# A change to a kernel

A Trainium2 kernel in raw Bass. Each change is traced through the code before it is run; then its result is given, and at the end why.

## The inputs

From the reference program:

~~~python
D_MODEL = 1024
BATCH = 1
SEQ = 256
DEPTH = 1
D_FF = 2816
A_HEADS = 8
A_HEAD_DIM = 64
A_WIDTH = A_HEADS * A_HEAD_DIM
MOBA_BLOCK = 256
MOBA_TOPK = 3
Q_CHUNK = 64
G_GROUPS = 8
G_CHUNK = 128
G_WIDTH = 512
G_GROUP_DIM = G_WIDTH // G_GROUPS
IN_WIDTH = 3 * A_WIDTH + 2 * G_WIDTH
N_BRANCHES = 2
EPS = 1e-6
N_META = 16
NORM_EPS = 1e-6
HG_HEADS = 8
HG_DK = D_MODEL // HG_HEADS
HG_DV = D_MODEL // HG_HEADS
HG_WIDTH = HG_HEADS * HG_DK
HG_CHUNK = 16
MLA_HEADS = 8
QK_NOPE = 128
QK_ROPE = 64
V_HEAD = 128
Q_LORA = 256
KV_LORA = 256
ROPE_THETA = 10000.0
ATTN_BLOCK = 128
FFN_HIDDEN = ((8 * D_MODEL + 3 * 256 - 1) // (3 * 256)) * 256
IN_SIZES = (HG_WIDTH, HG_WIDTH, HG_WIDTH, HG_WIDTH,
            Q_LORA, KV_LORA, QK_ROPE,
            D_MODEL, D_MODEL)
IN_COLS = sum(IN_SIZES)
_drawn_inputs = setup_inputs
def setup_inputs(seed=0):
    out = dict(first_inputs(seed))
    for name, value in second_inputs(seed + 1).items():
        if name != "x":
            out[name + "_2"] = value
    return out
def setup_inputs(seed=0):
    import zlib
    import numpy as np
    out = dict(_drawn_inputs(seed))
    spreads = {}
    factors = {'gmlp_ln_g': 6.617,
     'gmlp_ln_b': 8.0,
     'b_gate': 8.0,
     'b_gate_2': 8.0,
     'lb_logits_2': 16.969,
     'hg_norm_g_2': 26.184,
     'q_a_norm_g_2': 8.0,
     'kv_a_norm_g_2': 8.0,
     'mix_post_g_2': 3.463,
     'ffn_pre_g_2': 3.474,
     'ffn_post_g_2': 16.215}
    for name, (base, spread) in spreads.items():
        noise = np.random.default_rng([zlib.crc32(name.encode()), seed]).standard_normal(out[name].shape)
        drawn = base * np.exp(spread * noise) if base else spread * noise
        out[name] = __import__('jax').numpy.asarray(drawn.astype(out[name].dtype))
    for name, factor in factors.items():
        out[name] = (out[name] * factor).astype(out[name].dtype)
    return out
~~~

## The kernel

This version passes the check below. Parts that the changes do not touch are left out, as marked.

~~~python
from contextlib import ExitStack
import numpy as np
import concourse.bass as bass
from concourse import mybir
F32 = mybir.dt.float32
F32R = mybir.dt.float32r
ALU = mybir.AluOpType
ACT = mybir.ActivationFunctionType
AX_X = mybir.AxisListType.X
P = 128
D = 1024
DC = D // P
SEQ = 256
META = 16
L2 = SEQ + META
# ... lines 16 to 20 left out
NT = SEQ // P
EPS = 1e-6
AH, AD = 8, 64
AW = AH * AD
GG, GC, GW = 8, 128, 512
GD = GW // GG
HH, HC = 8, 16
NOPE, ROPE, VH = 128, 64, 128
# ... lines 29 to 42 left out
VEC = {}
# ... lines 44 to 57 left out
    row = np.arange(P)
# ... lines 59 to 78 left out
""".split()
SEMS2 = """
# ... lines 81 to 87 stand in the diff
    ctx = ExitStack()
    with ctx:
        def sb(name, shape, dt):
            return ctx.enter_context(nc.sbuf_tensor(name, shape, dt))
# ... lines 92 to 95 left out
        ps = ctx.enter_context(nc.psum_tensor("ps", [P, 8, 512], F32))
# ... lines 97 to 103 left out
        a_hi = sb("a_hi", [P, DC, SEQ], F32R)
        a_lo = sb("a_lo", [P, DC, SEQ], F32R)
        h = sb("h", [P, DC, SEQ], F32)
        sq = sb("sq", [P, DC, SEQ], F32)
        ar = sb("ar", [P, 17408], F32)
        tab = sb("tab", [P, TAB], F32)
        ident = sb("ident", [P, P], F32)
        vec = sb("vec", [P, NVEC], F32)
        gfp = sb("gfp", [P, DC], F32)
# ... lines 113 to 119 stand in the diff
        rcol = sb("rcol", [P, 2, 8], F32)
        mask = tab[:, T_MASK:T_MASK + L2]
        lvl = tab[:, T_LVL:].bitcast(mybir.dt.int32).rearrange("p (l t) -> p l t", t=P // 2)
        def view(at, *dims):
            n = int(np.prod(dims))
            v = ar[:, at:at + n]
            if len(dims) == 1:
                return v
            names = "abcd"[:len(dims)]
            return v.rearrange("p (" + " ".join(names) + ") -> p " + " ".join(names),
                               **dict(zip(names, dims)))
# ... lines 131 to 143 left out
        qT, kT = view(2048, 4, SEQ), view(3072, 4, SEQ)
        V1 = view(4096, NT, AW)
        uT = view(5120, 4, SEQ)
        vg = view(6144, NT, GW)
        gates = view(7168, 16, SEQ)
        S1 = view(11264, 4, 384)
        pT1 = view(12800, 4, 384)
        wsT = view(15360, GG, GC)
        gbias = view(16384, 4, GC)
        ln_g, ln_b = view(14336, GW), view(14848, GW)
        tA, tB = view(0, 1024), view(1024, 1024)
        tC, tD = view(11264, 1024), view(12288, 1024)
        meta = sb("meta", [P, 2, DC, META], F32)
# ... lines 157 to 171 stand in the diff
        K0 = P + META
        sq_flat = sq[:].rearrange("p c t -> p (c t)")
# ... lines 174 to 204 left out
        def up(n, it, per=6):
# ... lines 206 to 209 left out
        def mixer1_act(act, split_hi, input_hi):
# ... lines 211 to 219 left out
            def copy_probs(g):
                for o in range(4):
                    act.wait_ge(s["p1_T"], 4 * g + o + 1)
                    nc.scalar.copy(pT1[:, o, :], ps[:, 4 + o, 0:384]).then_inc(s["p1_copied"], 1)
            def attn_hi(g):
                act.wait_ge(s["pv1_mm"], g + 1)
                nc.scalar.activation(a_hi[:, 2 * g:2 * g + 2, :].rearrange("p c t -> p (c t)"), ps[:, 4, :],
                                     ACT.Copy).then_inc(s["attn_hi"], 1)
            for i in range(26):
                if i == 21:
                    for half in range(2):
                        act.wait_ge(s["merged1b"], half + 1)
                        nc.scalar.activation(x_hi[:, 4 + 2 * half:6 + 2 * half, X0:], pair(tC[:, 512 * half:512 * half + 512]),
                                             ACT.Copy).then_inc(s["m_hi"], 1)
# ... lines 234 to 236 left out
                if i == 19:
                    act.wait_ge(s["merged1"], 1)
                    nc.scalar.activation(x_hi[:, 0:4, X0:], tA.rearrange("p (c t) -> p c t", c=4), ACT.Copy).then_inc(s["m_hi"], 1)
# ... lines 240 to 247 left out
                if i == 10:
# ... lines 249 to 254 left out
                    nc.scalar.activation(small[:, 58:60], small[:, 49:57:4], ACT.Sqrt, bias=eps[:]).then_inc(s["std_ready"], 1)
# ... lines 256 to 261 left out
                if i == 15:
                    act.wait_ge(s["gm_ready"], 1)
                    nc.scalar.activation(a_hi[:, 4:8, :], tA.rearrange("p (c t) -> p c t", c=4), ACT.Copy).then_inc(s["gm_hi"], 1)
                if i == 17:
                    for c in range(16):
                        act.wait_ge(s["evac"], 10 + c // 2 + 1)
                        nc.scalar.activation(gates[:, c, :], gates[:, c, :], ACT.Sigmoid,
                                             bias=vec[:, VEC["b_gate"] + c:VEC["b_gate"] + c + 1]).then_inc(s["gsig_done"], 1)
        def mixer1_dve(dve, split_lo, seq, input_lo, residual, inverse):
# ... lines 271 to 298 left out
            def attn_lo(g):
                dve.wait_ge(s["attn_hi"], g + 1)
                nc.vector.tensor_tensor(a_lo[:, 2 * g:2 * g + 2, :].rearrange("p c t -> p (c t)"), ps[:, 4, :],
                                        a_hi[:, 2 * g:2 * g + 2, :].rearrange("p c t -> p (c t)").bitcast(F32),
                                        ALU.subtract).then_inc(s["attn_lo"], 1)
# ... lines 304 to 309 left out
            def layer_norm_apply():
                dve.wait_ge(s["std_ready"], 4)
                nc.vector.reciprocal(small[:, 60:62], small[:, 58:60]).then_inc(s["rstd_ready"], 1)
                dve.wait_ge(s["rstd_ready"], 4)
                for t in range(NT):
                    nc.vector.tensor_scalar(vg[:, t, :], vg[:, t, :], small[:, 48 + 4 * t:49 + 4 * t], small[:, 60 + t:61 + t],
                                            ALU.subtract, ALU.mult).then_inc(s["vln_ready"], 1)
            def merged_lo(k, c0, c1):
                src = tA if c0 == 0 else tC[:, SEQ * (c0 - 4):SEQ * (c1 - 4)]
                dve.wait_ge(s["m_hi"], k + 1)
                nc.vector.tensor_tensor(x_lo[:, c0:c1, X0:], src.rearrange("p (c t) -> p c t", t=SEQ), x_hi[:, c0:c1, X0:].bitcast(F32),
                                        ALU.subtract).then_inc(s["m_lo"], 1)
# ... lines 322 to 333 left out
            for i in range(26):
# ... lines 335 to 348 left out
                elif i < 22:
# ... lines 350 to 357 left out
                    if i == 21:
                        dve.wait_ge(s["evac"], 21)
                        for half in range(2):
                            v = slice(512 * half, 512 * half + 512)
                            op = nc.vector.tensor_tensor(tD[:, v], y[:, v], gt[:, v], ALU.mult)
                            op.then_inc(s["half_done"] if half == 0 else s["evac"], 1)
# ... lines 364 to 395 left out
                if i == 15:
                    spatial_gate()
                    dve.wait_ge(s["gm_hi"], 1)
                    nc.vector.tensor_tensor(a_lo[:, 4:8, :], tA.rearrange("p (c t) -> p c t", c=4),
                                            a_hi[:, 4:8, :].bitcast(F32), ALU.subtract).then_inc(s["gm_lo"], 1)
        def mixer2_act(act, split_hi, load_table):
            n = N_MIX2
            bg = vec[:, VEC["b_gate_2"]:]
            def pair_hi(p):
                act.wait_ge(s["pv2_mm"], p + 1)
                nc.scalar.activation(a_hi[:, 2 * p:2 * p + 2, :].rearrange("p c t -> p (c t)"), ps[:, 7, :],
                                     ACT.Copy).then_inc(s["mla_hi"], 1)
            for i in range(43):
                if i < 2:
                    src, sqs, dst, g = ((cq, cq_sq, a_hi[:, 0:2, :], "q_a_norm_g_2"), (ckv, ckv_sq, kv_part(a_hi), "kv_a_norm_g_2"))[i]
                    act.wait_ge(s["evac"], E2 + i + 1)
                    nc.scalar.activation(sqs, src, ACT.Square).then_inc(s["csq_done"], 1)
                    for c in range(2):
                        k = VEC[g] + c
                        nc.scalar.activation(dst[:, c, :], src[:, c, :], ACT.Copy, scale=vec[:, k:k + 1]).then_inc(s["ac_hi"], 1)
                if 35 <= i < 39:
                    j = i - 35
                    act.wait_ge(s["merged2"], j + 1)
                    nc.scalar.activation(x_hi[:, 2 * j:2 * j + 2, X0:], pair(mT[:, j % 2, :]), ACT.Copy).then_inc(s["m2_hi"], 1)
# ... lines 420 to 431 left out
                if i in (5, 6):
                    j = i - 5
                    act.wait_ge(s["evac"], E2 + i + 1)
                    for d, r in ((0, 32), (32, 0), (64, 96), (96, 64)):
                        nc.scalar.copy(q_sw[d:d + 32, 2 * j:2 * j + 2, :], q_pe[r:r + 32, 2 * j:2 * j + 2, :]).then_inc(s["swapped"], 1)
                if i == 3:
                    act.wait_ge(s["cmean_mm"], 1)
                    for dst, src in ((r_q, ps[:, 4, 0:SEQ]), (r_kv, ps[:, 5, 0:L2]),
                                     (rcol[:, 0, 2:5], ps[:, 6, 0:6].rearrange("p (t two) -> p t two", two=2)[:, :, 0])):
                        nc.scalar.activation(dst, src, ACT.Sqrt, scale=float(D // QL), bias=eps[:]).then_inc(s["cstd_ready"], 1)
                if i in MLA_PV:
                    pair_hi(MLA_PV[i])
                if i in MLA_S:
                    p = MLA_S[i]
                    for t in range(NT):
                        act.wait_ge(s["s2_biased"], 2 * p + t + 1)
                        for hh in range(2):
                            v = S2[:, hh, K0:] if t else S2[:, hh, 0:K0]
                            k = 2 * t + hh
                            nc.scalar.activation(v, v, ACT.Exp, bias=small[:, 8 + k:9 + k],
                                                 accum_out=small[:, 16 + k:17 + k]).then_inc(s["exp2_done"], 1)
                if i in MLA_T:
# ... lines 454 to 460 stand in the diff
                    nc.scalar.activation(q2[:, 2 * j:2 * j + 2, :], q2[:, 2 * j:2 * j + 2, :], ACT.Silu).then_inc(s["silu2_done"], 1)
                if 11 <= i < 15:
# ... lines 463 to 469 left out
                if i == 18:
                    for c in range(DC):
                        act.wait_ge(s["evac"], E2 + 15 + c // 2 + 1)
# ... lines 473 to 498 stand in the diff
                        nc.scalar.activation(a_hi[:, 4 * b:4 * b + 4, :], q2[:, 4 * b:4 * b + 4, :], ACT.Copy).then_inc(s["o_hi"], 1)
                if i == 34:
                    for c in range(DC):
                        act.wait_ge(s["evac"], E2 + 31 + c // 2 + 1)
                        nc.scalar.activation(gA[:, c, :], gA[:, c, :], ACT.Sigmoid, bias=bg[:, c:c + 1]).then_inc(s["gsiga_done"], 1)
        def mixer2_dve(dve, split_lo, seq, inverse, input_lo):
# ... lines 505 to 510 left out
            def pair_scores(p):
# ... lines 512 to 524 left out
                for t, (v, _, _, nk) in enumerate(parts):
                    dve.wait_ge(s["exp2_done"], 4 * p + 2 * t + 2)
                    r = small[:, 24 + 2 * t:26 + 2 * t]
                    seq(nc.vector.reciprocal(r, small[:, 16 + 2 * t:18 + 2 * t]))
                    nc.vector.tensor_tensor(v, v, r.unsqueeze(2).to_broadcast([P, 2, nk]), ALU.mult).then_inc(s["p2_ready"], 1)
            def pair_lo(p):
                dve.wait_ge(s["mla_hi"], p + 1)
                nc.vector.tensor_tensor(a_lo[:, 2 * p:2 * p + 2, :].rearrange("p c t -> p (c t)"), ps[:, 7, :],
                                        a_hi[:, 2 * p:2 * p + 2, :].rearrange("p c t -> p (c t)").bitcast(F32),
                                        ALU.subtract).then_inc(s["mla_lo"], 1)
            def forget(j):
                dve.wait_ge(s["fsig_done"], j + 1)
                for c in (2 * j, 2 * j + 1):
                    seq(nc.vector.tensor_scalar(f2[:, c, :], f2[:, c, :], lb[:, 5, c:c + 1], lb[:, 4, c:c + 1], ALU.mult, ALU.add))
                nc.vector.tensor_scalar(k2[:, 2 * j:2 * j + 2, :], f2[:, 2 * j:2 * j + 2, :], -1.0, 1.0, ALU.mult,
                                        ALU.add).then_inc(s["f_ready"], 1)
            def level(l):
                size = LEVELS[l]
                dve.wait_ge(s["lvl_mm"], l + 1)
                if size == 0:
                    nc.vector.tensor_tensor(q2, q2, f2[:, :, X0:], ALU.mult).then_inc(s["hg_ready"], 1)
                else:
# ... lines 547 to 555 left out
                    nk = kk.shape[2] // (2 * size)
                    o = kx[:, :, :, 0, :]
                    nc.vector.tensor_tensor(o, o, fk[:, :, :, 1, 0:1].to_broadcast([P, HH, nk, size]), ALU.mult).then_inc(s["dve_chain2"], 1)
                    qv = q2.rearrange("p h (b two s) -> p h b two s", two=2, s=size)[:, :, :, 1, :]
                    nc.vector.tensor_tensor(qv, qv, fx[:, :, :, 0, 0:1].to_broadcast([P, HH, nb, size]), ALU.mult).then_inc(s["dve_chain2"], 1)
# ... lines 561 to 564 left out
                    if l == len(LEVELS) - 1:
                        tot = f2[:, :, X0:X0 + 1].to_broadcast([P, HH, META])
                        nc.vector.tensor_tensor(meta[:, 0], k2[:, :, 0:META], tot, ALU.mult).then_inc(s["hg_ready"], 1)
                    else:
                        nc.vector.tensor_copy(meta[:, 1, 0, 0:1], f2[:, 0, 0:1]).then_inc(s["hg_ready"], 1)
# ... lines 570 to 587 left out
            nc.vector.tensor_scalar(std[:, 1, 0:META], ps[:, 5, 0:META], EPS, None, ALU.add).then_inc(s["m2_summed"], 1)
# ... lines 589 to 591 left out
            for i in range(43):
                if i < 39:
                    dve.wait_ge(s["slab_used"], n + i + 1)
                if i < 2:
# ... lines 596 to 604 left out
                    for c in range(2):
                        dve.wait_ge(s["ac_hi"], 2 * i + c + 1)
                        k = VEC[g] + c
                        nc.vector.scalar_tensor_tensor(out=lo[:, c, :], in0=src[:, c, :], scalar=vec[:, k:k + 1],
                                                       in1=hi[:, c, :].bitcast(F32), op0=ALU.mult, op1=ALU.subtract).then_inc(s["ac_lo"], 1)
                elif i == 2:
                    nc.vector.tensor_tensor(k_pe, ps[:, 7, 0:L2], R2, ALU.mult).then_inc(s["evac"], 1)
                elif i in (3, 4, 9, 10):
                    j = i - 3 if i < 5 else i - 7
                    nc.vector.tensor_tensor(q2[:, 2 * j:2 * j + 2, :], acc(i, SEQ), bc(R2[:, X0:], 2), ALU.mult).then_inc(s["evac"], 1)
                elif i in (5, 6):
                    k, j = 2 * (i % 2), i - 5
                    dve.wait_ge(s["c_ready"], 3)
                    nc.vector.tensor_tensor(qn[:, 4 * j:4 * j + 4, :], ps[:, k:k + 2, :].rearrange("p b (h t) -> p (b h) t", h=2),
                                            bc(r_q, 4), ALU.mult)
# ... lines 620 to 627 stand in the diff
                                                ALU.mult).then_inc(s["kv_left"], 1)
                    nc.vector.tensor_tensor(kn[:, 4 * j:4 * j + 2, :], ps[:, k:k + 2, 0:L2], bc(r_kv, 2), ALU.mult).then_inc(s["evac"], 1)
# ... lines 630 to 635 left out
                elif 19 <= i < 23:
                    j = i - 19
                    nc.vector.tensor_tensor(hiT[:, 2 * j:2 * j + 2, :], acc(i, L2), bc(R2, 2), ALU.mult).then_inc(s["evac"], 1)
# ... lines 639 to 650 left out
                elif 35 <= i < 39:
# ... lines 652 to 661 left out
                    nc.vector.tensor_tensor(x_lo[:, 2 * j:2 * j + 2, X0:], m, x_hi[:, 2 * j:2 * j + 2, X0:].bitcast(F32),
                                            ALU.subtract).then_inc(s["m2_lo"], 1)
                if i == 4:
                    for k, (dst, src) in enumerate(((r_q, r_q), (r_kv, r_kv), (rcol[:, 1, 2:5], rcol[:, 0, 2:5]))):
                        dve.wait_ge(s["cstd_ready"], k + 1)
                        nc.vector.reciprocal(dst, src).then_inc(s["c_ready"], 1)
# ... lines 668 to 683 left out
                if i == 29:
                    for b in range(2):
                        dve.wait_ge(s["o_mm"], 2 * b + 2)
# ... lines 687 to 693 stand in the diff
                    k = VEC["hg_norm_g_2"]
                    for b in range(2):
                        o = q2[:, 4 * b:4 * b + 4, :]
                        seq(nc.vector.tensor_tensor(o, o, ps[:, 4 + 2 * b:6 + 2 * b, :].rearrange("p b (h t) -> p (b h) t", h=2), ALU.mult))
                        nc.vector.scalar_tensor_tensor(out=o, in0=o, scalar=vec[:, k:k + 1], in1=hgs[:, 4 * b:4 * b + 4, :],
                                                       op0=ALU.mult, op1=ALU.mult).then_inc(s["o_final"], 1)
                if i == 31:
                    for b in range(2):
                        dve.wait_ge(s["o_hi"], b + 1)
                        nc.vector.tensor_tensor(a_lo[:, 4 * b:4 * b + 4, :], q2[:, 4 * b:4 * b + 4, :],
                                                a_hi[:, 4 * b:4 * b + 4, :].bitcast(F32), ALU.subtract).then_inc(s["o_lo"], 1)
# ... lines 705 to 729 left out
        def _(sp):
            xs = a["x"][0].rearrange("(i p) d -> p i d", p=P)
            w0 = a["ffn1_w_gate"][0].rearrange("(k p) c -> p k c", p=P)[:, :, 0:256]
            for half in range(2):
                c, k = slice(512 * half, 512 * half + 512), slice(4 * half, 4 * half + 4)
                sp.dma_start(x_tok[:, :, c], xs[:, :, c]).then_inc(s[f"x_loaded{half}"], 16)
# ... lines 736 to 757 left out
            def first_ffn_loads(wg, wu, wd):
# ... lines 759 to 761 left out
                sp.dma_start(meta_tok[0:META, :], a["meta_tokens_2"]).then_inc(s["meta_loaded"], 16)
# ... lines 763 to 807 left out
            sp.wait_ge(s["store_done"], 2 * 16 * NT)
        @block.gpsimd
        def _(pool):
# ... lines 811 to 823 left out
                        seq(last)
                last.then_inc(s["ss_ready"], 1)
# ... lines 826 to 832 stand in the diff
            nc.gpsimd.affine_select(out=ws, in_=ws, compare_op=ALU.is_ge, fill=0.0, base=0,
                                    pattern=[[0, GG], [-1, GC]], channel_multiplier=1).then_inc(s["ws_masked"], 1)
# ... lines 835 to 838 left out
            for half in range(2):
                src = a["gmlp_b_s"].rearrange("l (c two) i -> l two c i", two=2)[:, half]
                nc.gpsimd.dma_start(gbias[64 * half:64 * half + 64], src.partition_broadcast(64)).then_inc(s["gm_loaded"], 16)
# ... lines 842 to 846 left out
            nc.gpsimd.tensor_tensor(vg, vg, ln_b.unsqueeze(1).to_broadcast([P, NT, GW]), ALU.add).then_inc(s["vln_ready"], 1)
# ... lines 848 to 878 left out
            pool.wait_ge(s["mla_lo"], 4)
            nc.gpsimd.memset(AT, 0.0).then_inc(s["at_zero"], 1)
# ... lines 881 to 886 left out
        def _(act):
# ... lines 888 to 891 left out
            act.dma_start(ident[:], id_d).then_inc(s["id_loaded"], 16)
            act.dma_start(vrows[0:NVEC, :], vec_d).then_inc(s["vec_loaded"], 16)
            def split_hi(n, it=None):
# ... lines 895 to 910 left out
                nc.scalar.activation(o, i, ACT.Copy).then_inc(s["hi_ready"], 1)
            def squares(b):
                nc.scalar.activation(sq[:, 2 * b:2 * b + 2, :], h[:, 2 * b:2 * b + 2, :], ACT.Square).then_inc(s["sq_done"], 1)
            def input_hi(dst, g, base, bs=range(4), late=False):
                for b in bs:
                    act.wait_ge(s["h_new"], base + b + 1)
                    for c in (2 * b, 2 * b + 1):
                        nc.scalar.activation(dst[:, c, :], h[:, c, :], ACT.Copy, scale=g[:, c:c + 1]).then_inc(s["xhi_done"], 1)
                    if not late:
                        squares(b)
            def root(mean, src, dst=std[:, 0, X0:], loaded=False):
# ... lines 922 to 924 left out
                nc.scalar.activation(dst, src, ACT.Sqrt, bias=eps[:]).then_inc(s["std_ready"], 1)
# ... lines 926 to 1207 left out
        def _(pe):
# ... lines 1209 to 1264 left out
            def down_slab(f, n, J, last_one=False, it=None):
# ... lines 1266 to 1268 left out
                hh, hl = hidden_part(f, 0, J), hidden_part(f, 1, J)
                order = [(k, m) for m in range(DC) for k in range(2)] if last_one else [(k, m) for k in range(2) for m in range(DC)]
# ... lines 1271 to 1310 left out
            def ffn(f, base, norm, rec):
# ... lines 1312 to 1330 left out
                with pe.Fori(0, (PAIRS - 1) // 2) as it:
                    for b in range(2):
                        J = J0 + 1 + b
# ... lines 1334 to 1350 left out
            def branch_slab(n, c0, banks, nk=4, parts=None):
                slab_ready(n)
                wh, wl = wview(w_hi, n, nk), wview(w_lo, n, nk)
                for c in range(4):
                    o = ps[:, banks + c // 2, SEQ * (c % 2):SEQ * (c % 2) + SEQ]
                    for k in range(nk):
                        last = products(o, wh[:, k, P * c:P * c + P], wl[:, k, P * c:P * c + P],
                                        a_hi[:, c0 + k, :], a_lo[:, c0 + k, :], k == 0, k == nk - 1)
# ... lines 1359 to 1373 stand in the diff
                    for o in range(4):
                        for j in range(3):
                            last = nc.tensor.transpose(ps[:, 4 + o, P * j:P * j + P], S1[:, o, P * j:P * j + P], ident[:])
# ... lines 1377 to 1387 stand in the diff
                    for g in range(GG):
                        for t in range(NT):
# ... lines 1390 to 1435 left out
            def mixer2():
# ... lines 1437 to 1457 left out
                def kv_slab(n, banks, spare, i):
# ... lines 1459 to 1461 left out
                    for j in (1, 0, 2, 3):
                        if i == 8 and j in (0, 2):
                            pe.wait_ge(s["kv_left"], j // 2 + 1)
# ... lines 1465 to 1472 left out
                    for t, bank in zip(TILES, (spare, 6, 7)):
                        for k in range(2):
                            vh, vl = (v[:, k, :].rearrange("p (h c) -> p h c", h=4)[:, :, NOPE:] for v in (wh, wl))
                            o = ps[:, bank, :].rearrange("p (h c) -> p h c", h=4)
                            last = products(o, ch[:, k, t:t + P], cl[:, k, t:t + P], vh, vl, k == 0, k == 1)
# ... lines 1478 to 1487 stand in the diff
                    for hh in range(2):
# ... lines 1489 to 1507 stand in the diff
                        pe.wait_ge(s["f_ready"], 4)
                        pe.wait_ge(s["silu2_done"], 4)
                        pe.wait_ge(s["mla_lo"], 4)
# ... lines 1511 to 1516 left out
                    for hd in range(HH):
                        for t in range(NT):
                            o = ps[:, 4 + hd // 2, SEQ * (hd % 2) + P * t:SEQ * (hd % 2) + P * t + P]
                            q = q2[:, hd, P * t:P * t + P]
                            if size:
                                o, q = (v.rearrange("p (b two s) -> p b two s", two=2, s=size)[:, :, 1, :] for v in (o, q))
                            last = nc.tensor.matmul(o, k2[:, hd, X0 + P * t:X0 + P * t + P], q, start=True, stop=True)
# ... lines 1524 to 1531 stand in the diff
                        for hd in range(HH):
# ... lines 1533 to 1542 stand in the diff
                    pe.wait_ge(s["lvl_done"], 32)
# ... lines 1544 to 1562 stand in the diff
                    nc.tensor.matmul(ps[:, 4, 0:SEQ], ones[:], ss[:, 0, X0:], start=True, stop=True)
                    nc.tensor.matmul(ps[:, 5, 0:L2], ones[:], ss[:, 1, :], start=True, stop=True).then_inc(s["mean_done"], 1)
                first_slabs(n, [[ps[:, 0, 0:SEQ], ps[:, 1, 0:SEQ]], [ps[:, 2, 0:L2], ps[:, 3, 0:L2]]], [xs, xf], 24, means)
                for i in range(2, 43):
                    if 3 <= i < 39:
                        pe.wait_ge(s["evac"], E2 + i - 1)
                    if i == 9:
                        pe.wait_ge(s["kv_left"], 5)
# ... lines 1571 to 1583 left out
                    elif i < 39:
                        if i == 23:
                            pe.wait_ge(s["mla_lo"], 4)
                        if i == 24:
                            pe.wait_ge(s["vm_copied"], 1)
                        if i == 35:
                            pe.wait_ge(s["o_lo"], 2)
# ... lines 1591 to 1614 left out
                        level(LSLOT[i])
                    if i == 23:
# ... lines 1617 to 1642 stand in the diff
                for i in range(NT):
                    last = nc.tensor.matmul(ps[:, 0, P * i:P * i + P], rcol[:, 1, i:i + 1].to_broadcast([P, P]), ident[:], start=True, stop=True)
# ... lines 1645 to 1650 left out
            nc.tensor.transpose(ps[:, 0, 0:NVEC], vrows[0:NVEC, :], ident[0:NVEC, 0:NVEC]).then_inc(s["vec_T"], 1)
# ... lines 1652 to 1703 left out
~~~

## The check

Each version is built for the chip and then run in the instruction-level simulator with its race detector on. The run must end, and the outputs must be finite and agree with the reference within bounds. A version can fail by a data race, a semaphore race, a deadlock, NaN or inf, wrong values, a read of memory that it has not written, or a refusal by the build. The simulator fills memory that was never written with NaN and refuses most reads of bytes that still belong to an earlier tile. The race detector takes semaphore waits and drains, with what follows from them, as order. Queue order serves between TensorE's matmuls and transposes, except in the row-tile case below; on another engine it does not order a compute instruction's write after an earlier compute instruction's read, whatever the distance. It also counts as data races, when nothing orders them, two engines on one PSUM bank and 32-partition quadrant, reads included; two matmuls from different row tiles of one tiling mode into one bank and quadrant; and two Pool instructions in which different Q7 cores both read or both write the same 16 partitions, the cores being counted from each operand's start partition. A wait on an engine's compute instruction covers its earlier compute instructions. Most reads of SBUF or PSUM bytes last written under another tensor's name are refused, padding included.

## Change 1, to the kernel above

~~~diff
--- before.py
+++ after.py
@@ -81,7 +81,7 @@
 sq2_done ss2_ready m2_summed x2_done csq_done css_ready cmean_mm cstd_ready c_ready ac_hi ac_lo kv_left swapped rope_done
 s2_mm s2_masked s2_biased exp2_done p2_ready p2_T p2_copied pv2_mm mla_hi mla_lo
 silu2_done fsig_done f_ready at_zero hg_ready lvl_mm lvl_done vT vm_T v_copied vm_copied cross_mm cross_copied
-am_mm am_copied o_mm o_ready osq_done osum_mm ostd_done orec_ready obc_mm o_final o_hi o_lo
+o_mm o_ready osq_done osum_mm ostd_done orec_ready obc_mm o_final o_hi o_lo
 gsigb_done gsiga_done merged2 m2_hi m2_lo mg_done msq_done mg_scaled spread h_first
 """.split()
 def program(nc, a, vec_d, id_d, tab_d, out):
@@ -113,7 +113,7 @@
         lb = sb("lb", [P, 6, DC], F32)
         ones = sb("ones", [P, P], F32)
         eps = sb("eps", [P, 1], F32)
-        pick = sb("pick", [P, 2 * HH - 1], F32)
+        pick = sb("pick", [P, 63], F32)
         ss = sb("ss", [P, 2, L2], F32)
         std = sb("std", [P, 2, L2], F32)
         rstd = sb("rstd", [P, 2, L2], F32)
@@ -157,15 +157,16 @@
         out_tok = view(2048, NT, D)
         q2, k2, f2 = view(0, HH, SEQ), view(2048, HH, L2), view(4224, HH, L2)
         gA = view(4224, DC, SEQ)
-        Am = view(4224, HH, SEQ)
+        Am = view(4224, 2, SEQ)
         cq, ckv, q_sw = view(4224, 2, SEQ), view(4736, 2, L2), view(5280, 4, SEQ)
         qn, hiT, hgs = view(6400, HH, SEQ), view(6400, HH, L2), view(6400, HH, SEQ)
         kn, yb, sq2 = view(8576, HH, L2), view(8576, DC, SEQ), view(8576, DC, SEQ)
         V2, V2m = view(10752, NT, D), view(12800, D)
+        V2h = view(12800, 2, P)
         AT = view(13824, HH, 3, P)
         q_pe, k_pe, k_sw = view(13824, 4, SEQ), view(14848, L2), view(15120, L2)
         S2 = view(15120, 2, P + META + L2)
-        pT2, pT2m = view(15952, 2, 384), view(16896, 2, SEQ)
+        pT2, pT2m = view(15952, 2, 384), view(16896, SEQ)
         mT = view(13824, 2, 512)
         mg = view(0, DC, SEQ)
         yg = view(4096, DC, SEQ)
@@ -454,7 +455,9 @@
                     p = MLA_T[i]
                     act.wait_ge(s["p2_T"], p + 1)
                     nc.scalar.copy(pT2, ps[:, 5:7, 0:384]).then_inc(s["p2_copied"], 1)
-                    nc.scalar.copy(pT2m[0:META].rearrange("p c t -> p (c t)"), ps[0:META, 4, :]).then_inc(s["p2_copied"], 1)
+                    for odd in range(2):
+                        op = nc.scalar.copy(pT2m[32 * odd:32 * odd + META, :], ps[32 * odd:32 * odd + META, 4, 0:SEQ])
+                    op.then_inc(s["p2_copied"], 1)
                 if i in (3, 4, 9, 10):
                     j = i - 3 if i < 5 else i - 7
                     act.wait_ge(s["evac"], E2 + i + 1)
@@ -473,26 +476,27 @@
                         nc.scalar.activation(gB[:, c, :], gB[:, c, :], ACT.Sigmoid, bias=bg[:, DC + c:DC + c + 1]).then_inc(s["gsigb_done"], 1)
                 if i == 23:
                     act.wait_ge(s["vm_T"], 1)
-                    nc.scalar.copy(V2m[0:META], ps[0:META, 0:2, :].rearrange("p b c -> p (b c)")).then_inc(s["vm_copied"], 1)
+                    for j in range(4):
+                        m = slice(32 * j, 32 * j + META)
+                        op = nc.scalar.copy(V2h[m].rearrange("p r c -> p (r c)"), ps[m, 0, 0:2 * P])
+                    op.then_inc(s["vm_copied"], 1)
                     act.wait_ge(s["vT"], 1)
                     for t in range(NT):
                         nc.scalar.copy(V2[:, t, :], ps[:, 4 + 2 * t:6 + 2 * t, :].rearrange("p b c -> p (b c)")).then_inc(s["v_copied"], 1)
                 if i == 27:
                     act.wait_ge(s["cross_mm"], 1)
                     nc.scalar.copy(AT[:, :, 1, :], ps[:, 4:6, :].rearrange("p b (h t) -> p (b h) t", h=4)).then_inc(s["cross_copied"], 1)
-                    nc.scalar.copy(Am[0:META, 0:4, :].rearrange("p h t -> p (h t)"),
-                                   ps[0:META, 6:8, :].rearrange("p b t -> p (b t)")).then_inc(s["cross_copied"], 1)
-                if i == 28:
-                    act.wait_ge(s["am_mm"], 1)
-                    nc.scalar.copy(Am[0:META, 4:8, :].rearrange("p h t -> p (h t)"),
-                                   ps[0:META, 4:6, :].rearrange("p b t -> p (b t)")).then_inc(s["am_copied"], 1)
+                    for j in range(4):
+                        m = slice(32 * j, 32 * j + META)
+                        op = nc.scalar.copy(Am[m].rearrange("p r t -> p (r t)"), ps[m, 6, :])
+                    op.then_inc(s["cross_copied"], 1)
                 if i == 29:
                     for b in range(2):
                         act.wait_ge(s["o_ready"], b + 1)
                         nc.scalar.activation(k2[:, 4 * b:4 * b + 4, 0:SEQ], q2[:, 4 * b:4 * b + 4, :], ACT.Square).then_inc(s["osq_done"], 1)
                 if i == 30:
                     act.wait_ge(s["osum_mm"], 1)
-                    nc.scalar.activation(std[0:HH, 1, 0:SEQ], ps[0:HH, 4, 0:SEQ], ACT.Sqrt, bias=eps[0:HH]).then_inc(s["ostd_done"], 1)
+                    nc.scalar.activation(std[:, 1, 0:SEQ], ps[:, 4, 0:SEQ], ACT.Sqrt, bias=eps[:]).then_inc(s["ostd_done"], 1)
                 if i == 31:
                     for b in range(2):
                         act.wait_ge(s["o_final"], b + 1)
@@ -620,8 +624,12 @@
                     nc.vector.tensor_tensor(q_pe[:, 2 * j:2 * j + 2, :], pair(ps[:, 12 - i, :]), bc(r_q, 2), ALU.mult).then_inc(s["evac"], 1)
                 elif i in (7, 8):
                     k, j = 2 * (i % 2), i - 7
-                    nc.vector.tensor_scalar(V2m[0:META, 512 * j:512 * j + 512], ps[0:META, 2 - k, :], rcol[0:META, 1, 2:3], None,
-                                            ALU.mult).then_inc(s["kv_left"], 1)
+                    vm = V2m[:, 512 * j:512 * j + 512].rearrange("p (h c) -> p h c", h=4)
+                    for odd in range(2):
+                        op = nc.vector.tensor_scalar(vm[32 * odd:32 * odd + META, odd:4:2, :],
+                                                     ps[0:META, 2 - k, :].rearrange("p (h c) -> p h c", h=4)[:, odd:4:2, :],
+                                                     rcol[0:META, 1, 2:3], None, ALU.mult)
+                    op.then_inc(s["kv_left"], 1)
                     nc.vector.tensor_tensor(kn[:, 4 * j + 2:4 * j + 4, :], ps[:, 4:6, 0:L2], bc(r_kv, 2), ALU.mult).then_inc(s["kv_left"], 1)
                     for t in range(NT):
                         nc.vector.tensor_scalar(V2[:, t, 512 * j:512 * j + 512], ps[:, 6 + t, :], rcol[:, 1, 3 + t:4 + t], None,
@@ -687,7 +695,7 @@
                         nc.vector.tensor_copy(q2[:, 4 * b:4 * b + 4, :], ps[:, 4 + 2 * b:6 + 2 * b, :].rearrange("p b (h t) -> p (b h) t", h=2)).then_inc(s["o_ready"], 1)
                 if i == 30:
                     dve.wait_ge(s["ostd_done"], 1)
-                    nc.vector.reciprocal(std[0:HH, 0, 0:SEQ], std[0:HH, 1, 0:SEQ]).then_inc(s["orec_ready"], 1)
+                    nc.vector.reciprocal(std[:, 0, 0:SEQ], std[:, 1, 0:SEQ]).then_inc(s["orec_ready"], 1)
                 if i == 31:
                     dve.wait_ge(s["obc_mm"], 1)
                     dve.wait_ge(s["silu2_done"], 8)
@@ -826,7 +834,7 @@
             ssx = ss[:, 0, X0:]
             nc.gpsimd.memset(eps[:], EPS)
             seq(nc.gpsimd.memset(pick[:], 0.0))
-            nc.gpsimd.memset(pick[:, HH - 1:HH], 1.0 / P)
+            nc.gpsimd.memset(pick[:, 31:32], 1.0 / P)
             nc.gpsimd.memset(ones[:], 1.0 / D).then_inc(s["ones_ready"], 1)
             sum_squares(ssx, sq, "sq_done", 0, DC - 2)
             pool.wait_ge(s["ws_loaded"], 16)
@@ -1359,15 +1367,18 @@
                 last.then_inc(s["slab_used"], 1)
             def mixer1():
                 n = N_MIX1
-                order = (0, 2, 1, 3)
                 def scores(g):
                     pe.wait_ge(s["evac"], 4)
-                    for o, j in enumerate(order):
-                        c, r = 2 * g + j // 2, AD * (j % 2)
-                        nc.tensor.matmul(ps[:, 6 + o // 2, P * (o % 2):P * (o % 2) + P], qT[r:r + AD, c, 0:P],
-                                         kT[r:r + AD, c, 0:P], start=True, stop=True)
-                        last = nc.tensor.matmul(ps[:, 4 + o // 2, SEQ * (o % 2):SEQ * (o % 2) + SEQ], qT[r:r + AD, c, P:],
-                                                kT[r:r + AD, c, :], start=True, stop=True)
+                    for c2 in range(2):
+                        c = 2 * g + c2
+                        for half in range(2):
+                            r = AD * half
+                            nc.tensor.matmul(ps[:, 6 + half, P * c2:P * c2 + P], qT[r:r + AD, c, 0:P],
+                                             kT[r:r + AD, c, 0:P], start=True, stop=True)
+                        for half in range(2):
+                            r = AD * half
+                            last = nc.tensor.matmul(ps[:, 4 + half, SEQ * c2:SEQ * c2 + SEQ], qT[r:r + AD, c, P:],
+                                                    kT[r:r + AD, c, :], start=True, stop=True)
                     last.then_inc(s["s1_mm"], 1)
                 def turn_probs(g):
                     pe.wait_ge(s["p1_ready"], 2 * g + 2)
@@ -1377,11 +1388,13 @@
                         last.then_inc(s["p1_T"], 1)
                 def attend(g):
                     pe.wait_ge(s["p1_copied"], 4 * g + 4)
-                    for o, j in enumerate(order):
-                        v = AD * (4 * g + j)
-                        out_ = ps[AD * (j % 2):AD * (j % 2) + AD, 4, SEQ * (j // 2):SEQ * (j // 2) + SEQ]
-                        nc.tensor.matmul(out_, V1[:, 0, v:v + AD], pT1[:, o, 0:SEQ], start=True, stop=False)
-                        last = nc.tensor.matmul(out_[:, P:], V1[:, 1, v:v + AD], pT1[:, o, SEQ:], start=False, stop=True)
+                    for c2 in range(2):
+                        for t in range(NT):
+                            for half in range(2):
+                                v, o = AD * (4 * g + 2 * c2 + half), 2 * half + c2
+                                out_ = ps[AD * half:AD * half + AD, 4, SEQ * c2 + P * t:SEQ * c2 + SEQ]
+                                probs = pT1[:, o, SEQ:] if t else pT1[:, o, 0:SEQ]
+                                last = nc.tensor.matmul(out_, V1[:, t, v:v + AD], probs, start=t == 0, stop=t == 1)
                     last.then_inc(s["pv1_mm"], 1)
                 def spatial():
                     pe.wait_ge(s["vln_ready"], 3)
@@ -1478,10 +1491,14 @@
                     last.then_inc(s["slab_used"], 1)
                 def scores(p):
                     for hh in range(2):
-                        hd, r = 2 * p + hh, ROPE * hh
-                        for o, t, nk in ((ps[:, 5 + hh, 0:K0], 0, K0), (ps[:, 5 + hh, K0:K0 + L2], P, L2)):
-                            nc.tensor.matmul(o, qn[:, hd, t:t + P], kn[:, hd, 0:nk], start=True, stop=False)
-                            last = nc.tensor.matmul(o, q_pe[r:r + ROPE, p, t:t + P], k_pe[r:r + ROPE, 0:nk], start=False, stop=True)
+                        hd = 2 * p + hh
+                        nc.tensor.matmul(ps[:, 5 + hh, 0:K0], qn[:, hd, 0:P], kn[:, hd, 0:K0], start=True, stop=False, skip_group_check=True)
+                        nc.tensor.matmul(ps[:, 5 + hh, K0:K0 + L2], qn[:, hd, P:], kn[:, hd, :], start=False, stop=False, skip_group_check=True)
+                    for c, t, nk in ((0, 0, K0), (K0, P, L2)):
+                        for hh in range(2):
+                            r = ROPE * hh
+                            last = nc.tensor.matmul(ps[:, 5 + hh, c:c + nk], q_pe[r:r + ROPE, p, t:t + P], k_pe[r:r + ROPE, 0:nk],
+                                                    start=False, stop=True, skip_group_check=True)
                     last.then_inc(s["s2_mm"], 1)
                 def turn_probs(p):
                     pe.wait_ge(s["p2_ready"], 2 * p + 2)
@@ -1489,19 +1506,20 @@
                         for j, c in enumerate((META, K0 + META, K0 + META + P)):
                             nc.tensor.transpose(ps[:, 5 + hh, P * j:P * j + P], S2[:, hh, c:c + P], ident[:])
                         for t in range(NT):
-                            last = nc.tensor.transpose(ps[0:META, 4, SEQ * hh + P * t:SEQ * hh + P * t + P],
-                                                       S2[:, hh, K0 * t:K0 * t + META], ident[:])
+                            last = nc.tensor.matmul(ps[32 * hh:32 * hh + META, 4, P * t:P * t + P],
+                                                    S2[:, hh, K0 * t:K0 * t + META], ident[:], start=True, stop=True)
                     last.then_inc(s["p2_T"], 1)
                 def attend(p):
                     pe.wait_ge(s["p2_copied"], 2 * p + 2)
                     if p:
                         pe.wait_ge(s["mla_lo"], p)
-                    for hh in range(2):
-                        v = VH * (2 * p + hh)
-                        o = ps[:, 7, SEQ * hh:SEQ * hh + SEQ]
-                        nc.tensor.matmul(o, V2[:, 0, v:v + VH], pT2[:, hh, 0:SEQ], start=True, stop=False)
-                        nc.tensor.matmul(o[:, P:], V2[:, 1, v:v + VH], pT2[:, hh, SEQ:], start=False, stop=False)
-                        last = nc.tensor.matmul(o, V2m[0:META, v:v + VH], pT2m[0:META, hh, :], start=False, stop=True)
+                    heads = [(ps[:, 7, SEQ * hh:SEQ * hh + SEQ], VH * (2 * p + hh)) for hh in range(2)]
+                    for hh, (o, v) in enumerate(heads):
+                        nc.tensor.matmul(o, V2[:, 0, v:v + VH], pT2[:, hh, 0:SEQ], start=hh == 0, stop=False, skip_group_check=True)
+                        nc.tensor.matmul(o[:, P:], V2[:, 1, v:v + VH], pT2[:, hh, SEQ:], start=False, stop=False, skip_group_check=True)
+                    for hh, (o, v) in enumerate(heads):
+                        m = slice(32 * hh, 32 * hh + META)
+                        last = nc.tensor.matmul(o, V2m[m, v:v + VH], pT2m[m, :], start=False, stop=True, skip_group_check=True)
                     last.then_inc(s["pv2_mm"], 1)
                 def level(l):
                     if l == 0:
@@ -1524,8 +1542,9 @@
                     last.then_inc(s["lvl_mm"], 1)
                 def turn_v():
                     pe.wait_ge(s["evac"], E2 + 23)
-                    for hd in range(HH):
-                        last = nc.tensor.transpose(ps[0:META, hd // 4, P * (hd % 4):P * (hd % 4) + P], hiT[:, hd, 0:META], ident[:])
+                    for r in range(2):
+                        for j in range(4):
+                            last = nc.tensor.matmul(ps[32 * j:32 * j + META, 0, P * r:P * r + P], hiT[:, 2 * j + r, 0:META], ident[:], start=True, stop=True)
                     last.then_inc(s["vm_T"], 1)
                     pe.wait_ge(s["lvl_done"], 20)
                     for t in range(NT):
@@ -1533,10 +1552,14 @@
                             last = nc.tensor.transpose(ps[:, 4 + 2 * t + hd // 4, P * (hd % 4):P * (hd % 4) + P],
                                                        hiT[:, hd, X0 + P * t:X0 + P * t + P], ident[:])
                     last.then_inc(s["vT"], 1)
-                def meta_scores(hd, bank):
-                    for t, km in enumerate((k2[:, hd, 0:META], meta[:, 0, hd, :])):
-                        c = SEQ * (hd % 2) + P * t
-                        last = nc.tensor.matmul(ps[0:META, bank, c:c + P], km, q2[:, hd, P * t:P * t + P], start=True, stop=True)
+                def meta_scores():
+                    for r in range(2):
+                        for t in range(NT):
+                            c = SEQ * r + P * t
+                            for j in range(4):
+                                hd = 2 * j + r
+                                km = meta[:, 0, hd, :] if t else k2[:, hd, 0:META]
+                                last = nc.tensor.matmul(ps[32 * j:32 * j + META, 6, c:c + P], km, q2[:, hd, P * t:P * t + P], start=True, stop=True)
                     return last
                 def cross():
                     pe.wait_ge(s["hg_ready"], 8)
@@ -1544,19 +1567,22 @@
                     for hd in range(HH):
                         nc.tensor.matmul(ps[:, 4 + hd // 4, P * (hd % 4):P * (hd % 4) + P], k2[:, hd, X0:X0 + P],
                                          q2[:, hd, P:], start=True, stop=True)
-                    for hd in range(4):
-                        last = meta_scores(hd, 6 + hd // 2)
-                    last.then_inc(s["cross_mm"], 1)
+                    meta_scores().then_inc(s["cross_mm"], 1)
                 def recurrence_out():
-                    pe.wait_ge(s["am_copied"], 1)
+                    pe.wait_ge(s["cross_copied"], 2)
                     for hd in range(HH):
                         o = ps[:, 4 + hd // 2, SEQ * (hd % 2):SEQ * (hd % 2) + SEQ]
                         v = P * hd
-                        nc.tensor.matmul(o, V2[:, 0, v:v + P], AT[:, hd, 0:2, :].rearrange("p j t -> p (j t)"), start=True, stop=False)
-                        nc.tensor.matmul(o[:, P:], V2[:, 1, v:v + P], AT[:, hd, 2, :], start=False, stop=False)
-                        last = nc.tensor.matmul(o, V2m[0:META, v:v + P], Am[0:META, hd, :], start=False, stop=True)
-                        if hd % 2:
-                            last.then_inc(s["o_mm"], 1)
+                        nc.tensor.matmul(o, V2[:, 0, v:v + P], AT[:, hd, 0:2, :].rearrange("p j t -> p (j t)"), start=hd % 2 == 0, stop=False,
+                                         skip_group_check=True)
+                        nc.tensor.matmul(o[:, P:], V2[:, 1, v:v + P], AT[:, hd, 2, :], start=False, stop=False, skip_group_check=True)
+                    for r in range(2):
+                        for j in range(4):
+                            m = slice(32 * j, 32 * j + META)
+                            last = nc.tensor.matmul(ps[:, 4 + j, SEQ * r:SEQ * r + SEQ], V2h[m, r, :], Am[m, r, :], start=False, stop=True,
+                                                    skip_group_check=True)
+                            if r:
+                                last.then_inc(s["o_mm"], 1)
                 def means():
                     pe.wait_ge(s["ss_ready"], 4)
                     pe.wait_ge(s["ss2_ready"], 1)
@@ -1617,26 +1643,24 @@
                         turn_v()
                     if i == 27:
                         cross()
-                    if i == 28:
-                        pe.wait_ge(s["cross_copied"], 2)
-                        for hd in range(4, 8):
-                            last = meta_scores(hd, 4 + (hd - 4) // 2)
-                        last.then_inc(s["am_mm"], 1)
                     if i == 29:
                         recurrence_out()
                     if i == 30:
-                        for hd in range(HH):
-                            if hd % 4 == 0:
-                                pe.wait_ge(s["osq_done"], hd // 4 + 1)
-                            last = nc.tensor.matmul(ps[0:HH, 4, 0:SEQ], pick[:, HH - 1 - hd:2 * HH - 1 - hd], k2[:, hd, 0:SEQ],
-                                                    start=hd == 0, stop=hd == HH - 1)
+                        pe.wait_ge(s["osq_done"], 2)
+                        for r in range(2):
+                            for j in range(4):
+                                last = nc.tensor.matmul(ps[32 * j:32 * j + 32, 4, 0:SEQ], pick[:, 31 - r:63 - r], k2[:, 2 * j + r, 0:SEQ],
+                                                        start=r == 0, stop=r == 1)
                         last.then_inc(s["osum_mm"], 1)
                     if i == 31:
                         pe.wait_ge(s["orec_ready"], 1)
                         pe.wait_ge(s["o_ready"], 2)
-                        for hd in range(HH):
-                            last = nc.tensor.matmul(ps[:, 4 + hd // 2, SEQ * (hd % 2):SEQ * (hd % 2) + SEQ],
-                                                    ident[0:HH, hd:hd + 1].to_broadcast([HH, P]), std[0:HH, 0, 0:SEQ], start=True, stop=True)
+                        for r in range(2):
+                            for j in range(4):
+                                m = slice(32 * j, 32 * j + 32)
+                                last = nc.tensor.matmul(ps[:, 4 + j, SEQ * r:SEQ * r + SEQ],
+                                                        ident[m, 32 * j + r:32 * j + r + 1].to_broadcast([32, P]), std[m, 0, 0:SEQ],
+                                                        start=True, stop=True)
                         last.then_inc(s["obc_mm"], 1)
                 token_sums(5, "msq_done")
                 pe.wait_ge(s["rstd_ready"], 8)
~~~

### Trace

1. Hunks in the diff's order.
- SEMS2: drops `am_mm`, `am_copied`.
- `pick`: 15 to 63 columns.
- Views: `Am` becomes (2, SEQ) at 4224, `V2h` (2, P) is added at 12800, `pT2m` becomes (SEQ) at 16896.
- ACT: `pT2m` copied in two 16-row pieces from bank 4; `V2h` in four pieces from bank 0; `Am` in four from bank 6; slot 28 removed; the `std` root covers 128 partitions.
- DVE: `V2m` odd heads go to partitions 32–47; the reciprocal covers 128 partitions.
- Pool: the `pick` one sits at column 31.
- PE mixer1: `scores` and `attend` loops reordered (banks 4–7, and 4).
- PE mixer2: `scores` (banks 5, 6), `turn_probs` (4–6), `attend` (7), `turn_v` (0), `meta_scores` (6), `recurrence_out` (4–7), slots 28, 30 and 31.

2. Semaphores. Are the removed names still used in the printed lines? The waiter on `am_copied` is now `pe.wait_ge(s["cross_copied"], 2)`. ACT slot 27 increments that once after the `AT` copy and once on the last `Am` piece, giving 2, and the latter covers the three pieces before it. `p2_copied` stays two per pair, against `2 * p + 2`. `kv_left` stays four per slab: `V2m`, `kn`, and two of `V2`. `o_mm` gets one per j at r=1, four in all, as before. Counts agree.

3. mixer1 `scores`: half 0 uses rows 0–63, half 1 rows 64–127. Outputs are banks `6 + half` and `4 + half`. Do two row tiles share a bank? c2 only moves the column; each bank sees one half. The old `o` was 2·half + c2, so bank and column are unchanged.

4. mixer1 `attend`: contraction is 128 rows, so there is one row tile. Half 0 writes partitions 0–63 and half 1 writes 64–127 of bank 4. With c2=0, each half's `start` at t=0 clears only its own two quadrants, and t=1 adds in columns 128–255. With c2=1 the start clears bits of a group already complete. Values stand.

5. mixer2 `scores`: `start=True` on columns 0–143 of bank 5+hh clears the bank's bits; columns 144–415 with `start=False` find clear bits and overwrite. The rope parts then add. Their row tiles are 0 and 64, but hh also picks the bank (5 or 6), so no bank is shared by the two tiles.

6. `turn_probs`: matmul of `S2[:, hh, K0*t:...]` (128×16) by `ident` gives its transpose on partitions 32·hh to 32·hh+15 of bank 4, columns P·t. All four use 128 rows; hh moves the column tile. ACT reads `ps[32 * odd:32 * odd + META, 4, 0:SEQ]` after `p2_T`, so `pT2m` rows 0–15 and 32–47 are written before `attend` reads them. It ends at 17152, within 17408.

7. `V2m`: for slab j, `vm[32 * odd:32 * odd + META, odd:4:2, :]` gets heads 4j+odd and 4j+odd+2. `attend` reads head 2p+hh at rows 32·hh, which is that parity, so every byte has a writer. The scalar `rcol[0:META, ...]` matches the input rows. The shifted output has a start of 32.

8. mixer2 `attend`, p=0. hh=0 starts bank 7, clearing all bits, and writes columns 0–255; hh=1 writes 256–511 over clear bits; the second key tile adds. Sums so far are right. Next comes the second loop: `m = slice(32 * hh, 32 * hh + META)` and `nc.tensor.matmul(o, V2m[m, v:v + VH], pT2m[m, :], ...)`. At hh=0 the operands start at partition 0 with K=16, so the row tile is 0. At hh=1 they start at partition 32 with K=16, so the row tile is 32. Both have M=128 output columns: one tiling mode, two row tiles. Outputs are `ps[:, 7, 0:256]` and `ps[:, 7, 256:512]`: the same bank 7, all four quadrants.

9. Does anything order these two? They are adjacent on PE, with no wait and no other matmul between them. Queue order does not serve across these two row tiles. Do disjoint columns save them? The Trainium skill, on PSUM, states that two TensorE writes from different row tiles of one tiling mode into one bank × quadrant raise the collision, and that the guard goes by bank × quadrant rather than by address. The old code read `V2m[0:META]` for both heads, a single row tile, so this pair is new. It occurs for p = 0, 1, 2, 3 on every schedule.

10. `turn_v`: 128-row matmuls put head 2j+r at partitions 32j, column P·r of bank 0. ACT copies these into `V2h[m]`, and slot 24 waits on `vm_copied`. Columns 12800–13055 overlay `V2m`, whose last `attend` precedes this: slot 23 waits on `mla_lo` 4.

11. `meta_scores`: 128-row contractions at column tiles 32j, bank 6, columns up to 511; `Am[m]` copies all 512. `Am` overlays `f2`, whose readers finish by `hg_ready` 8, which `cross` awaits.

12. `recurrence_out`: an even head's start clears bank 4+j, and the odd head overwrites clear columns. The meta part has row tile 32j, but its output is bank `4 + j`, a different bank for each tile. `o_mm` 2 covers banks 4 and 5. This is the separation that step 8 lacks.

13. Slot 30: `pick[:, 31 - r:63 - r]` has its one in column r, so row 32j+r gets head 2j+r's mean and the other rows get 0. Four column tiles with r=0 start and r=1 stop occupy separate quadrants. The unused rows give sqrt(EPS), with reciprocal about 1000, finite. Slot 31 selects row 32j+r and writes bank 4+j from row tile j alone.

14. Space: `pick` grows by 192 bytes per partition; the full total cannot be formed from what is printed. The group check on the interleaved starts in step 13 is not shown and carries no verdict.

15. Weighing. Counts, layouts and accumulation bits hold, so wrong values or a hang are not indicated. The definite fault is in mixer2's `attend`: row tiles 0 and 32 both write bank 7 in the same quadrants, back to back, for every pair. The race detector counts exactly that as a data race, so the forecast is a failure there.

Verdict before the run: it fails with a data race (chance of passing: 4 in 100).

### Result

The version failed with a data race.

~~~text
PsumBankConflict: PSUM bank conflict (core 0): PE WRITE(ps) and the earlier PE WRITE(ps) both use PSUM bank 7, partitions 0-31, and nothing orders them: the earlier instruction is PE instruction #5082 and engine PE is only synchronized with PE instructions through #5029. PSUM collision: two Tensor Engine matmuls from different row tiles (stationary operands at SBUF partitions 0 and 32, tiling mode 32x128) write the same PSUM bank quadrant (partitions 0-127 and 0-127) without ordering. The PE array runs different row tiles of one tiling mode concurrently; on trn2 this is NRT error 1004 (PSUM_COLLISION) at 4 or more fp32 columns per matmul and silently wrong sums at 1-2 columns.
Prior Instruction I-5703 :  PE Matmult out=[dt.float32@ps_set+3584:[[4096, 128], [1, 256]]] in=[dt.float32@ar_set+16896:[[17408, 16], [1, 256]], dt.float32@ar_set+12800:[[17408, 16], [1, 128]]] start_tensor_calc=False stop_tensor_calc=True tile_size=(32, 128) tile_position=(0, 0) 
Current Instruction I-5704 :  PE Matmult out=[dt.float32@ps_set+3840:[[4096, 128], [1, 256]]] in=[dt.float32@ar_set+573952:[[17408, 16], [1, 256]], dt.float32@ar_set+569984:[[17408, 16], [1, 128]]] start_tensor_calc=False stop_tensor_calc=True tile_size=(32, 128) tile_position=(32, 0)  update:S[pv2_mm]++1
~~~

## Trying a fix

Step 8 found this fault in mixer2's `attend`. Instructions I-5703 and I-5704 are its hh=0 and hh=1 `V2m` products, at tile positions (0, 0) and (32, 0), writing bank 7. A wait on the first product must precede the second; both row slices can stay.

~~~diff
--- before.py
+++ after.py
@@ -82,5 +82,5 @@
 s2_mm s2_masked s2_biased exp2_done p2_ready p2_T p2_copied pv2_mm mla_hi mla_lo
 silu2_done fsig_done f_ready at_zero hg_ready lvl_mm lvl_done vT vm_T v_copied vm_copied cross_mm cross_copied
-o_mm o_ready osq_done osum_mm ostd_done orec_ready obc_mm o_final o_hi o_lo
+am_mm o_mm o_ready osq_done osum_mm ostd_done orec_ready obc_mm o_final o_hi o_lo
 gsigb_done gsiga_done merged2 m2_hi m2_lo mg_done msq_done mg_scaled spread h_first
 """.split()
@@ -1520,5 +1520,9 @@
                     for hh, (o, v) in enumerate(heads):
                         m = slice(32 * hh, 32 * hh + META)
+                        if hh:
+                            pe.wait_ge(s["am_mm"], p + 1)
                         last = nc.tensor.matmul(o, V2m[m, v:v + VH], pT2m[m, :], start=False, stop=True, skip_group_check=True)
+                        if hh == 0:
+                            last.then_inc(s["am_mm"], 1)
                     last.then_inc(s["pv2_mm"], 1)
                 def level(l):
~~~

Each pair's first product increments `am_mm`, and the second waits for `p + 1`, so no two row tiles meet in bank 7. The next pair is already held by `mla_lo`. The wait follows its own increment in the queue, so it cannot block. The name `am_mm` was free and the change had dropped two. The other row-tile splits go to separate banks. The remaining risk is a later fault in slots 23 to 31, which the stopped run had not reached. Chance of passing: 86 in 100.

The patched version passed the check.

The pass confirms that the wait on `am_mm` closes the conflict in bank 7 and that no later fault, in slots 23 to 31 or after, was hidden behind it in the simulator; the patched version was not run on a chip. The patch cures the fault. It gives up the overlap of the two `V2m` products that the row tiles allowed. Keeping both heads' meta rows at partition 0 would also serve, but would drop that split.

## Why change 1 failed

The rule that decides the case comes from the check's statement: queue order serves between TensorE's matmuls and transposes, except between two matmuls from different row tiles of one tiling mode into one bank and quadrant. Before the change, both heads read `V2m[0:META]` and `pT2m[0:META, hh, :]`, so both meta products ran in one row tile and queue order was enough between them.

The fault is real on a chip too: the skill's PSUM page reports error 1004 at four or more fp32 columns, and each matmul here has 256.

The trace in hindsight. The forecast of a data race was right. Steps 8 and 9 decided it, and they hold.

Step 11's claim that the readers of `f2` finish by `hg_ready` 8 rests partly on left-out lines. The runs settle step 14's open doubt: the failing version was built and simulated as far as mixer2's first pair, and the patched version keeps the interleaved starts of step 13, so neither the group check nor space refused them. The patched version's pass also supports steps 10 to 13 in the simulator.

To carry over. When small-contraction matmuls are moved to different start partitions so that they run in different row tiles, check the bank and quadrants of each output: matmuls from different row tiles of one tiling mode, next to each other or not, need separate PSUM banks, separate quadrants of one bank, or an ordering wait or explicit drain, and disjoint columns do not help.
